# A change to a kernel

A Trainium2 kernel in raw Bass. Each change is traced through the code before it is run; then its result is given, and at the end why.

## The inputs

From the reference program:

~~~python
D_MODEL = 1024
BATCH = 1
SEQ = 512
DEPTH = 2
DEC_BATCH = 8
DEC_SEQ = 4
PAST_LEN = 4096
PAGE_SIZE = 128
MIX_WIDTH = D_MODEL
H_GLA = 4
DV_GLA = (MIX_WIDTH // 2) // H_GLA
DK_GLA = DV_GLA // 2
GATE_RANK = 16
GATE_TEMP = 16.0
H_RET = 4
DK_RET = (MIX_WIDTH // 2) // H_RET
DV_RET = DK_RET
D_FF = ((8 * D_MODEL // 3 + 127) // 128) * 128
CHUNK = 64
ROPE_BASE = 10000.0
EPS = 1e-6
PROJ_SIZES = (H_GLA * DK_GLA, H_GLA * DK_GLA, H_GLA * DV_GLA, H_GLA * DV_GLA, GATE_RANK,
              H_RET * DK_RET, H_RET * DK_RET, H_RET * DV_RET, H_RET * DV_RET)
PROJ_COLS = sum(PROJ_SIZES)
kernel_name = "hymba_gla_retnet_macaron_step"
_drawn_inputs = setup_inputs
def setup_inputs(seed: int = 0) -> dict:
    key = jax.random.key(seed)
    ks = jax.random.split(key, 16)
    f = jnp.float32
    nrm = lambda k, shape, s: jax.random.normal(k, shape, f) * s
    return {
        "x_prompt": nrm(ks[0], (BATCH, SEQ, D_MODEL), 1.0),
        "x_sample": nrm(ks[1], (DEC_BATCH, DEC_SEQ, D_MODEL), 1.0),
        "state_gla": nrm(ks[2], (DEPTH, DEC_BATCH, H_GLA, DK_GLA, DV_GLA), 2.0),
        "state_ret": nrm(ks[3], (DEPTH, DEC_BATCH, H_RET, DK_RET, DV_RET), 2.0),
        "norm_g": 1.0 + nrm(ks[4], (DEPTH, 6, D_MODEL), 0.05),
        "w1_gu": nrm(ks[5], (DEPTH, D_MODEL, 2 * D_FF), D_MODEL ** -0.5),
        "w1_down": nrm(ks[6], (DEPTH, D_FF, D_MODEL), D_FF ** -0.5),
        "w2_gu": nrm(ks[7], (DEPTH, D_MODEL, 2 * D_FF), D_MODEL ** -0.5),
        "w2_down": nrm(ks[8], (DEPTH, D_FF, D_MODEL), D_FF ** -0.5),
        "w_in": nrm(ks[9], (DEPTH, D_MODEL, PROJ_COLS), D_MODEL ** -0.5),
        "w_a2": nrm(ks[10], (DEPTH, GATE_RANK, H_GLA * DK_GLA), GATE_RANK ** -0.5),
        "b_a": nrm(ks[11], (DEPTH, H_GLA * DK_GLA), 0.1),
        "gn_gla": 1.0 + nrm(ks[12], (DEPTH, H_GLA * DV_GLA), 0.05),
        "gn_ret": 1.0 + nrm(ks[13], (DEPTH, H_RET * DV_RET), 0.05),
        "w_out": nrm(ks[14], (DEPTH, MIX_WIDTH, D_MODEL), MIX_WIDTH ** -0.5),
    }
def setup_inputs(seed=0):
    import zlib
    import numpy as np
    out = dict(_drawn_inputs(seed))
    spreads = {}
    factors = {}
    for name, (base, spread) in spreads.items():
        noise = np.random.default_rng([zlib.crc32(name.encode()), seed]).standard_normal(out[name].shape)
        drawn = base * np.exp(spread * noise) if base else spread * noise
        out[name] = __import__('jax').numpy.asarray(drawn.astype(out[name].dtype))
    for name, factor in factors.items():
        out[name] = (out[name] * factor).astype(out[name].dtype)
    return out
~~~

## The kernel

This version passes the check below. Parts that the changes do not touch are left out, as marked.

~~~python
from contextlib import ExitStack
import concourse.bass as bass
from concourse import mybir
F32 = mybir.dt.float32
F32R = mybir.dt.float32r
U8 = mybir.dt.uint8
ALU = mybir.AluOpType
ACT = mybir.ActivationFunctionType
AX = mybir.AxisListType
P = 128
EPS = 1e-6
LN_EXP = "natural_log_exp_and_others"
GATE_TEMP = 16.0
SPLIT_SLOTS = 4
UNITS = 4
UNIT_KT = 8
CH = 128
LEVELS = (64, 32, 16, 8, 4, 2, 1)
X_PARTS = 4
class Signal:
    def __init__(self, sem, per_layer):
        self.sem, self.per = sem, per_layer
    def at(self, l, i):
        return l * self.per + (i + 1)
def const_layout(HR, T, TS, NS):
    cols, at = {}, 0
# ... lines 27 to 32 left out
def trunk_kernel(nc, x_prompt, x_sample, state_gla, state_ret, norm_g, w1_gu, w1_down, w2_gu, w2_down,
                 w_in, w_a2, b_a, gn_gla, gn_ret, w_out, consts, masks,
                 y_prompt, y_sample, gla_p, ret_p, gla_s, ret_s, gammas):
    DEPTH, NS, HG, DKG, DV = state_gla.shape
    HR, DKR = state_ret.shape[2:4]
    TP, D = x_prompt.shape[1:]
    DS = x_sample.shape[1]
    TS = NS * DS
    T = TP + TS
    HALF = T // 2
    TA = 2 * CH
    TOK = (slice(0, TA), slice(TA, T))
    KD = D // P
    KP = KD // 2
    FF = w1_down.shape[1]
    KF = FF // P
    GR = w_a2.shape[1]
    NCH = TP // CH
    HA = HG + HR
    QT = HG * DKG // P
    NN = norm_g.shape[1]
    DOWN_KT = [(KF + UNITS - 1 - u) // UNITS for u in range(UNITS)]
    FULL_KT = [KD] * UNITS
    HELD_UNITS = (0, 1, 2)
    HELD = sum(DOWN_KT[u] for u in HELD_UNITS)
    cc, _ = const_layout(HR, T, TS, NS)
# ... lines 59 to 69 left out
    IN_GROUPS = (("qk_a", 0), ("q_r", RET_Q), ("k_r", RET_K), ("v_a", GLA_V), ("v_r", RET_V),
                 ("g_a", GLA_G), ("g_r", RET_G))
    NIN = 1 + UNITS * len(IN_GROUPS)
    UP_GROUPS, DOWN_GROUPS, OUT_GROUPS = KF // 2, KD, KD // UNITS
    UP = (0, UP_GROUPS + DOWN_GROUPS + len(IN_GROUPS) + OUT_GROUPS)
    DOWN = (UP[0] + UP_GROUPS, UP[1] + UP_GROUPS)
    WIN = DOWN[0] + DOWN_GROUPS
    WOUT = WIN + len(IN_GROUPS)
    GROUPS = DOWN[1] + DOWN_GROUPS
    NL = len(LEVELS)
# ... lines 80 to 88 left out
    ROT0 = 1 + UNITS
    V_LAST = 5 * UNITS
    G0 = V_LAST + 1
    S = NCH
    QUADS = P // TS
    KR, KG = HR * P, QT * P
    IN_ORDER = (1, 2, 3, 0) + tuple(range(4, NIN))
    IN_BANK = [6, 0, 2, 4] + [2 * (t % 2) for t in range(4, NIN)]
# ... lines 97 to 107 stand in the diff
            return ctx.enter_context(nc.sbuf_tensor(name, shape, dt))
        def sem(name):
            return ctx.enter_context(nc.semaphore(name))
        def sig(name, per_layer):
            return Signal(sem(name), per_layer)
        def overlay(*tensors):
            out = []
            with ExitStack() as place:
                for name, shape, dt in tensors:
                    out.append(place.enter_context(nc.sbuf_tensor(name, shape, dt)))
            return out
        x = sb("x", [P, KD, T])
        raw = sb("raw", [P, UNITS, UNIT_KT, P])
        w_hi = sb("w_hi", [P, SPLIT_SLOTS, UNIT_KT // 2, P], F32R)
        w_lo = sb("w_lo", [P, SPLIT_SLOTS, UNIT_KT // 2, P], F32R)
        cst = sb("cst", [P, consts.shape[1]])
# ... lines 124 to 135 left out
        _, held = overlay(("ahead_of_held", [P, KD * T], F32), ("held", [P, HELD, 2, P], F32R))
# ... lines 137 to 140 left out
        _, v_spread, k_spread = overlay(
# ... lines 142 to 160 left out
        v_tok, k_tok, a_ret, s_ret, o_tok, rms, v_ret_s = overlay(
            ("v_tok", [P, 2, HA, P], F32),
            ("k_tok", [P, HR * P + QT * P], F32),
            ("a_ret", [P, HR, CH], F32),
            ("s_ret", [P, 2, HR, DV], F32),
            ("o_tok", [P, HA, P], F32), ("rms", [P, 2, HA], F32), ("v_ret_s", [TS, HR, P], F32))
        v_rows, = overlay(("v_rows", [P, 2, HA, P], F32R))
        _, y_out, o_lo, o_hi = overlay(("ahead_of_v_t", [P, 7 * QT * T + QT * HALF], F32), ("y_out", [P, KD, T], F32),
# ... lines 169 to 175 stand in the diff
        QW = NS * TS
        q_gla_s = acc[:, 0:QT * QW].rearrange("p (q t) -> p q t", t=QW)
        q_ret_s = v_tok[:, 0].rearrange("p h v -> p (h v)")[:, 0:HR * QW].rearrange("p (h t) -> p h t", t=QW)
        def v_by_batch(i):
            return v_rows[:, (i + 1) % 2].rearrange("p h v -> p (h v)")[:, 0:NS * DV].rearrange("p (b v) -> p b v", b=NS)
        ps = ctx.enter_context(nc.psum_tensor("ps", [P, 8, 512], F32))
        ps_row = ps.rearrange("p b c -> p (b c)")
        def pair(i):
            at = 2 * i * 512 + 512 - TA
            return ps_row[:, at:at + T]
        def bank_part(bank, a):
            return ps[:, bank, 512 - TA:512] if a == 0 else ps[:, bank + 1, 0:T - TA]
        def c(name, parts=P):
            a, b = cc[name]
            return cst[0:parts, a:b]
        ident, ones, eps = c("ident"), c("ones"), c("eps")
# ... lines 192 to 199 left out
        raw_ready = [sem(f"raw_ready{i}") for i in range(UNITS)]
# ... lines 201 to 203 left out
        split_used = [sem(f"split_used{i}") for i in range(SPLIT_SLOTS)]
        x_turned = sem("x_turned")
        s_zeroed = sem("s_zeroed")
        w_a2_loaded, a_loaded = sem("w_a2_loaded"), sem("a_loaded")
# ... lines 208 to 213 stand in the diff
        acc_step = sig("acc_step", 3 * (KD - 2))
        post_sum, post_log, post_ready = sig("post_sum", 3 * 2), sig("post_log", 3 * 2), sig("post_ready", 3 * 2)
        x_ready = sig("x_ready", 3 * 2 * KP)
        y_scaled = sig("y_scaled", 3 * 2 * KP)
        gate_scaled, up_scaled = sig("gate_scaled", 2 * KF), sig("up_scaled", 2 * KF)
        gate_silu, h_prod = sig("gate_silu", 2 * KF), sig("h_prod", 2 * KF)
        hh_ready, h_ready = sig("hh_ready", 2 * KF), sig("h_ready", 2 * KF)
        in_read = sig("in_read", NIN)
        z_ready, z_abs, z_min = sig("z_ready", 1), sig("z_abs", 1), sig("z_min", 1)
        z_exp, z_ln, log_gate, b_ready = sig("z_exp", 1), sig("z_ln", 1), sig("log_gate", 1), sig("b_ready", 1)
        swapped, rot_parts, rotated = sig("swapped", 2 * HR), sig("rot_parts", 2 * HR), sig("rotated", 2 * HR)
        silu_done = sig("silu_done", HA)
        diff_ready, exp_ready, prod_ready = sig("diff_ready", NL + 1), sig("exp_ready", NL + 2), sig("prod_ready", NL + 2)
# ... lines 227 to 240 left out
        v_masked, s_delta, s_updated = sig("v_masked", HA), sig("s_delta", HA), sig("s_updated", HA)
# ... lines 242 to 251 left out
        def wait(eng, signal, l, i):
            eng.wait_ge(signal.sem, signal.at(l, i))
        def split_slot(u, half):
            return 2 * (u % 2) + half
        def half_units(kt):
            return (0, 0, (kt + 1) // 2), (1, (kt + 1) // 2, kt // 2)
        UNIT_ORDER = tuple((u, half) for u in range(UNITS) for half in range(2))
        PAIR_ORDER = ((0, 0), (1, 0), (0, 1), (1, 1)) + UNIT_ORDER[4:]
        def wait_unit(eng, g, u):
            eng.wait_ge(split_used[split_slot(u, 1)], 2 * g + (u // 2 + 2))
        def wait_in_tile(eng, l, t):
            wait_unit(eng, l * GROUPS + (WIN + (t - 1) // UNITS), (t - 1) % UNITS)
        def y_buf(q):
            return y_out if q == 1 else y
# ... lines 266 to 272 stand in the diff
            else:
                eng.wait_ge(x_ready.sem, X0 + (l * 3 + q - 1) * 2 * KP + a * KP + k // 2 + 1)
        def weight_place(u, half, k0, n, keep, third=False):
            if third:
                return w_third[:, k0:k0 + n, 0, :], w_third[:, k0:k0 + n, 1, :]
            if keep:
                at = sum(DOWN_KT[:u]) + k0
                return held[:, at:at + n, 0, :], held[:, at:at + n, 1, :]
            s = split_slot(u, half)
            return w_hi[:, s, 0:n, :], w_lo[:, s, 0:n, :]
# ... lines 283 to 291 left out
        def _(sp):
            sp.dma_start(cst[:, 0:cc["cos"][0]], consts[:, 0:cc["cos"][0]]).then_inc(loaded, 16)
# ... lines 294 to 297 left out
            def unit(g, u, rows, kt):
                sp.wait_ge(split_ready[split_slot(u, 1)], 2 * g + (u // 2 + 1))
                sp.sem_inc(units_issued, 1)
                sp.dma_start(raw[:, u, 0:kt, :], rows.rearrange("(k p) m -> p k m", p=P)).then_inc(raw_ready[u], 16)
            def k_parts(g, w, l, cols, kts):
                k0 = 0
# ... lines 304 to 338 left out
            sp.dma_start(y_sample.rearrange("b t d -> (b t) d"), y_tok[0:TS, NCH, :]).then_inc(stored, 16)
            sp.wait_ge(stored, 4 * 16)
        @block.gpsimd
        def _(pool):
# ... lines 343 to 345 left out
            def group(g, kts, order=UNIT_ORDER, keep=(), first=False):
                for i, (u, half) in enumerate(order):
                    _, k0, n = half_units(kts[u])[half]
                    hi, lo = weight_place(u, half, k0, n, u in keep, first and u == 2)
                    pool.wait_ge(hi_split, g * (2 * UNITS) + (i + 1))
                    pool.tensor_tensor(lo, raw[:, u, k0:k0 + n, :], hi.bitcast(F32), ALU.subtract)\
                        .then_inc(split_ready[split_slot(u, half)], 1)
# ... lines 353 to 358 left out
            def mask_queries(l):
                pool.wait_ge(tables_loaded, 16)
                wait(pool, o_ready, l, NCH - 2)
# ... lines 362 to 366 left out
                for n, src, dst in ((QT, q_dec, q_gla_s), (HR, q_r, q_ret_s)):
                    for b0, nb in ((0, NS - 1), (NS - 1, 1)):
                        t0, at, step_ = TP + b0 * DS, b0 * (TS + DS), (TS + DS if nb > 1 else DS)
# ... lines 370 to 395 left out
        def _(pe):
            for s in range(SPLIT_SLOTS):
                pe.sem_inc(split_used[s], 1)
            def wait_split(g, u, half):
                pe.wait_ge(split_ready[split_slot(u, half)], 2 * g + (u // 2 + 3))
            def products(wh, wl, hi, lo, kx, bank, start, stop, parts=(0, 1)):
                for n, (w, v) in enumerate(((wh, hi), (wh, lo), (wl, hi))):
                    for a in parts:
                        mm = pe.matmul(bank_part(bank, a), w, v[:, kx, TOK[a]], start=(start and n == 0),
                                       stop=(stop and n == 2))
                return mm
            def unit(g, u, kt, hi, lo, k0, bank, first, last, before_k=None, halves=(0, 1)):
                for half, h0, n in half_units(kt):
                    if half not in halves:
                        continue
                    s = split_slot(u, half)
                    wait_split(g, u, half)
                    for k in range(n):
                        if before_k:
# ... lines 415 to 423 stand in the diff
                    mm = pe.matmul(bank_part(6, a), ones, x_sq[:, 0, TOK[a]], start=True, stop=True)
                mm.then_inc(pre_sum.sem, 1)
            def up_chunk(g, par):
                for j in range(2):
                    unit(g, 2 * par + j, KD, xs_hi, xs_lo, 0, 4 * par + 2 * j, True, True)
            def first_three(l, q, g0):
                for a in range(2):
                    for half, k0, n in half_units(KD):
# ... lines 432 to 434 left out
                        for k in range(n):
                            wait(pe, xs_ready, l, (q * 2 + a) * KD + k0 + k)
                            for j in range(2):
# ... lines 438 to 440 left out
                                if a == 1 and k == n - 1:
                                    mm.then_inc(split_used[s], 1)
                            if a == 0 and k0 + k == 1 and (l, q) in STATS_BEHIND:
                                post_stats(*STATS_BEHIND[l, q], 1)
                    for half, k0, n in half_units(KD):
                        if a == 0:
                            wait_split(g0, 2, half)
                        for k in range(n):
                            mm = products(w_third[:, k0 + k, 0, :], w_third[:, k0 + k, 1, :], xs_hi, xs_lo, k0 + k, 4,
                                          k0 + k == 0, k0 + k == KD - 1, parts=(a,))
                        if a == 1:
# ... lines 452 to 459 stand in the diff
                unit(g0, 3, KD, xs_hi, xs_lo, 0, 6, True, True)
                with pe.Fori(1, UP_GROUPS) as i:
                    for par in range(2):
# ... lines 463 to 465 left out
                def down_tile(m, par, before_k=None):
                    k0 = 0
                    for u in range(UNITS):
                        unit(l * GROUPS + DOWN[f] + m, u, DOWN_KT[u], h_hi, h_lo, k0, 2 * par, u == 0, u == UNITS - 1,
# ... lines 470 to 473 left out
                with pe.Fori(1, DOWN_GROUPS // 2 - 1) as i:
                    for par in range(2):
                        pe.wait_ge(y_read.sem, l * y_read.per + i * 2 + (2 * f * (KD + 1) + par - 1))
                        down_tile(i * 2 + par, par)
                wait(pe, y_read, l, 2 * f * (KD + 1) + KD - 4)
                down_tile(KD - 2, 0)
                wait(pe, y_read, l, 2 * f * (KD + 1) + KD - 3)
                last_down_tile(l, f)
            def last_down_tile(l, f):
                g = l * GROUPS + DOWN[f] + KD - 1
                starts = [sum(DOWN_KT[:u]) for u in range(UNITS)]
                for a, order in ((0, (0, 1, 2, 3)), (1, (3, 0, 1, 2))):
                    for u in order:
                        for half, h0, n in half_units(DOWN_KT[u]):
# ... lines 488 to 491 left out
                            for k in range(n):
# ... lines 493 to 495 left out
                                if k == n - 1 and a == (0 if u in HELD_UNITS else 1):
                                    mm.then_inc(split_used[s], 1)
# ... lines 498 to 503 left out
            def post_stats(l, q, a):
                wait(pe, acc_step, l, q * (KD - 2) + KD - 3)
                pe.matmul(bank_part(4, a), ones, acc[:, TOK[a]], start=True, stop=False)
                wait(pe, y_sq, l, q * (KD + 1) + KD - 1 + a)
                pe.matmul(bank_part(4, a), ones, sq[:, (KD - 1) % 2, TOK[a]], start=False, stop=True)\
                    .then_inc(post_sum.sem, 1)
# ... lines 510 to 523 left out
            def gate_logits(l):
                wait(pe, in_read, l, 3)
                pe.wait_ge(w_a2_loaded, l * 32 + 32)
                for q in range(QT):
                    for a in range(2):
                        mm = pe.matmul(bank_part(4 + 2 * q, a), w_a2_sb[:, q * P:(q + 1) * P],
                                       tmp[0:2 * GR, 0, TOK[a]], start=True, stop=True)
                mm.then_inc(z_ready.sem, 1)
            def level_scores(l, n):
                m = LEVELS[n]
                wait(pe, prod_ready, l, 2 + n)
                if n == 0:
                    wait(pe, z_min, l, 0)
                if n >= 2:
# ... lines 538 to 561 stand in the diff
            def turn(l, c_):
                t0, b0 = c_ * CH, BANK0[c_]
                if c_ == 0:
                    wait(pe, in_read, l, V_LAST)
                    wait(pe, rotated, l, 2 * HR - 1)
                    wait(pe, scores_taken, l, NL + 1)
                elif c_ == 1:
                    wait(pe, o_normed, l, 0)
                elif c_ == 2:
# ... lines 571 to 582 left out
            def turn_sample(l, part):
                b0 = BANK0[S]
                if part == 0:
                    wait(pe, rows_spread, l, 0)
                    wait(pe, o_normed, l, NCH - 2)
                else:
                    wait(pe, o_gated, l, NCH - 3)
# ... lines 590 to 594 left out
            def scores(l, c_):
                t0, n, b0 = c_ * CH, (TS if c_ == S else CH), BANK0[c_]
                if c_ == S:
                    b0 = BANK0[NCH - 1] + 1
                    wait(pe, state_ready, l, NCH - 1)
# ... lines 600 to 611 left out
                for h in range(HG):
                    q, p = h // 2, h % 2
                    at = (HR + q) * P + p * DKG
# ... lines 615 to 656 left out
            def out_sample(l, heads):
# ... lines 658 to 672 left out
                for b in range(NS):
                    for h in heads:
                        if h < HG:
                            rows = slice(h % 2 * DKG, (h % 2 + 1) * DKG)
                            queries, state = q_gla_s[rows, h // 2, b * TS:(b + 1) * TS], gla_state[rows, h // 2, b, :]
                        else:
                            queries, state = q_ret_s[:, h - HG, b * TS:(b + 1) * TS], ret_state[:, h - HG, b, :]
# ... lines 680 to 682 left out
            def sample_delta(l, i):
                h = UPDATE_ORDER[i]
                wait(pe, v_masked, l, i)
                if i == 0:
                    wait(pe, k_low, l, 0)
                if i >= 2:
                    wait(pe, s_updated, l, i - 2)
                else:
                    wait(pe, o_gated, l, S - 1)
                tile = HR + h // 2 if h < HG else h - HG
                keys = k_split[:, tile * P:(tile + 1) * P]
                for a in range(2):
                    mm = pe.matmul(ps[:, 2 * (i % 2) + a, :], keys,
                                   v_by_batch(i)[:, a * NS // 2:(a + 1) * NS // 2, :], start=True, stop=True)
                mm.then_inc(s_delta.sem, 1)
# ... lines 698 to 722 left out
            def first_out_pair(l):
                g = l * GROUPS + WOUT
                for half, k0, n in half_units(KD):
                    for j in range(2):
                        wait_split(g, j, half)
                    for k in range(n):
                        if k0 + k == BACK_S_AT:
                            back(l, S)
                        wait(pe, ol_ready, l, k0 + k)
                        for j in range(2):
                            s = split_slot(j, half)
                            products(w_hi[:, s, k, :], w_lo[:, s, k, :], o_hi, o_lo, k0 + k, 4 + 2 * j, k0 + k == 0,
                                     k0 + k == KD - 1, parts=(0,))
                for j in range(2):
                    for half, k0, n in half_units(KD):
                        s = split_slot(j, half)
                        for k in range(n):
                            wait(pe, ol_ready, l, 2 * HA + k0 + k)
                            mm = products(w_hi[:, s, k, :], w_lo[:, s, k, :], o_hi, o_lo, k0 + k, 4 + 2 * j, k0 + k == 0,
                                          k0 + k == KD - 1, parts=(1,))
# ... lines 743 to 759 stand in the diff
                mm = pe.transpose(ps[:, 4, d * TS:(d + 1) * TS], x_tok[0:TS, NCH, d * P:(d + 1) * P], ident[0:TS, 0:TS])
            mm.then_inc(x_turned, 1)
            for d in range(KD):
                if d % (KD // X_PARTS) == 0:
# ... lines 764 to 768 left out
                for c_ in range(NCH):
# ... lines 770 to 799 left out
            for a in range(2):
                if a:
                    wait(pe, post_log, DEPTH - 1, 5)
                else:
                    wait(pe, y_read, DEPTH - 1, 3 * (KD + 1) - 1)
                for d in range(KD):
                    wait_x(pe, DEPTH, 0, a, d)
# ... lines 807 to 816 left out
        def _(act):
# ... lines 818 to 827 left out
            def post_root(l, q, a):
                wait(act, post_sum, l, 2 * q + a)
                root(acc[:, TOK[a]], bank_part(4, a), 2 * q + a, post_log, post_ready, l)
            def split_high(g, u, kts, halves_of=(0, 1), keep=False, third=False):
                for half in halves_of:
                    if half == 0:
                        act.wait_ge(raw_ready[u], g * 16 + 16)
                    _, k0, n = half_units(kts[u])[half]
                    if not keep and not third:
                        act.wait_ge(split_used[split_slot(u, half)], 2 * g + (u // 2 + 1))
                    hi, _ = weight_place(u, half, k0, n, keep, third)
                    act.activation(hi, raw[:, u, k0:k0 + n, :], ACT.Copy).then_inc(hi_split, 1)
# ... lines 840 to 846 left out
            def pre_norm(l, q, first=0):
# ... lines 848 to 852 left out
                if l == 0 and q == 0:
                    act.dma_start(cst[:, cc["cos"][0]:], consts[:, cc["cos"][0]:]).then_inc(tables_loaded, 16)
# ... lines 855 to 871 left out
            def up_pair(l, f, i, next_kts):
                for par in range(2):
                    at = l * gate_scaled.per + i * 2 + (f * KF + par + 1)
                    act.wait_ge(gate_scaled.sem, at)
                    act.activation(tmp[:, 0, :], tmp[:, 0, :], ACT.Silu).then_inc(gate_silu.sem, 1)
                    act.wait_ge(h_prod.sem, at)
# ... lines 878 to 885 left out
            def first_units(l, q, units):
                if q == 2 and l == DEPTH - 1:
                    return
                g = first_group(l + q // 2, (q + 1) % 3)
                for u, half in units:
                    split_high(g, u, FULL_KT, (half,))
# ... lines 892 to 902 left out
            def evict(l, q, m, cols=slice(0, T)):
                tile = pair((2 if q == 1 else 0) + m % 2)[:, cols]
                if m >= 2:
                    wait(act, acc_step, l, q * (KD - 2) + max(m - 2, 1) - 1)
                act.activation(sq[:, m % 2, cols], tile, ACT.Square).then_inc(y_sq.sem, 1)
                act.activation(y_buf(q)[:, m, cols], tile, ACT.Copy, scale=post_gain(l, q, m))\
                    .then_inc(y_read.sem, 1)
            def post_norm(l, q, g0, last_unit, after_tile=None):
# ... lines 911 to 915 left out
                for m in range(KD - 1):
                    split_before(l, q, g0, m)
                    wait_unit(act, *last_unit(g0, m))
                    evict(l, q, m)
                    split_behind(l, q, g0, m)
# ... lines 921 to 934 stand in the diff
                evict(l, q, KD - 1, TOK[0])
                first_units(l, q, UNIT_ORDER[2:4])
                post_root(l, q, 0)
                last = q == 2 and l == DEPTH - 1
# ... lines 939 to 942 left out
                evict(l, q, KD - 1, TOK[1])
# ... lines 944 to 988 left out
            def take_sample(l, part):
                wait(act, turned, l, S + part)
                bank = ps[:, BANK0[S] + part, :].rearrange("p (h v) -> p h v", v=DV)
                act.activation((v_gla_s, v_ret_s)[part][:, :, :], bank[0:TS], ACT.Copy)
                act.activation(v_split[:, HG * part:HG * part + HG, :], bank, ACT.Copy).then_inc(v_high.sem, 1)
# ... lines 994 to 997 left out
            def store_prompt_states(l):
                last = NCH - 1
                wait(act, state_ready, l, last)
                for p in range(2):
                    act.dma_start(gla_p[l, 0].rearrange("(q p) k v -> p k q v", p=2)[p],
                                  s_gla[p * DKG:(p + 1) * DKG, last % 2, p, :, :]).then_inc(states_stored, 16)
                act.dma_start(ret_p[l, 0].rearrange("h k v -> k h v"), s_ret[:, last % 2, :, :])\
                    .then_inc(states_stored, 16)
            def high_outputs(l, part):
                if part == 0:
                    wait(act, first_gated, l, 0)
                wait(act, o_gated, l, (0, NCH - 2, S - 1)[part])
                for h in range(HA):
# ... lines 1011 to 1019 stand in the diff
                    wait(act, s_updated, l, i)
                    act.dma_start(ret_s[l, :, h - HG].rearrange("b k v -> k b v"), ret_state[:, h - HG, :, :])\
                        .then_inc(states_stored, 16)
                elif h % 2:
                    wait(act, s_updated, l, i)
                    act.dma_start(gla_s[l, :, h - 1:h + 1].rearrange("b p k v -> (p k) b v"),
                                  gla_state[:, h // 2, :, :]).then_inc(states_stored, 16)
            act.preload_act_table_set(LN_EXP)
            act.dma_start(x_tok[0:TS, NCH, :], x_sample.rearrange("b t d -> (b t) d")).then_inc(loaded, 16)
# ... lines 1029 to 1040 left out
            for l in range(DEPTH):
# ... lines 1042 to 1053 left out
                act.activation(e_buf[:, :, :], e_buf[:, :, :], ACT.Exp, scale=-1.0).then_inc(z_exp.sem, 1)
                wait(act, z_exp, l, 0)
                act.activation(e_buf[:, :, :], e_buf[:, :, :], ACT.Ln, bias=ones[:, 0:1]).then_inc(z_ln.sem, 1)
# ... lines 1057 to 1111 left out
            act.activation(y_tok[0:TS, NCH, 0:W], ps[0:TS, 0, :], ACT.Copy).then_inc(y_copied, 1)
            act.wait_ge(states_stored, DEPTH * STATE_DMAS)
        @block.vector
        def _(dve):
# ... lines 1116 to 1129 left out
            def up(l, f):
                with dve.Fori(0, UP_GROUPS) as i:
                    for par in range(2):
                        at = l * gate_scaled.per + i * 2 + (f * KF + par + 1)
                        wait(dve, pre_ready, l, 2 * f)
                        wait_unit(dve, l * GROUPS + UP[f] + i, 2 * par + 1)
# ... lines 1136 to 1139 left out
                        dve.wait_ge(gate_silu.sem, at)
                        dve.wait_ge(up_scaled.sem, at)
                        dve.tensor_tensor(tmp[:, 0, :], tmp[:, 0, :], tmp[:, 1, :], ALU.mult).then_inc(h_prod.sem, 1)
                        dve.wait_ge(hh_ready.sem, at)
# ... lines 1144 to 1146 left out
                        dve.wait_ge(h_ready.sem, at)
# ... lines 1148 to 1155 left out
            def residual(l, q, pre=None):
# ... lines 1157 to 1159 left out
                for a in range(2):
                    n = TOK[a].stop - TOK[a].start
                    wait(dve, post_ready, l, 2 * q + a)
                    def scale_y(j):
                        yj = y_buf(q)[:, 2 * j:2 * j + 2, TOK[a]]
                        dve.tensor_tensor(yj, yj, acc[:, TOK[a]].rearrange("p (k t) -> p k t", k=1).broadcast_to([P, 2, n]),
                                          ALU.mult).then_inc(y_scaled.sem, 1)
                    def add_y(j):
                        wait(dve, y_scaled, l, (2 * q + a) * KP + j)
                        xj = x[:, 2 * j:2 * j + 2, TOK[a]]
                        dve.tensor_tensor(xj, xj, y_buf(q)[:, 2 * j:2 * j + 2, TOK[a]], ALU.add).then_inc(x_ready.sem, 1)
# ... lines 1171 to 1182 left out
            def take_tile(l, t):
# ... lines 1184 to 1188 left out
                if t == 0:
                    dve.tensor_tensor(tmp[0:2 * GR, 0, :], src[0:2 * GR], r[0:2 * GR], ALU.mult).then_inc(in_read.sem, 1)
# ... lines 1191 to 1195 left out
                dve.scalar_tensor_tensor(out=out[:, i, :], in0=src, scalar=scale, in1=r, op0=ALU.mult,
                                         op1=ALU.mult).then_inc(in_read.sem, 1)
            def rotate(l, n):
# ... lines 1199 to 1202 left out
                dve.scalar_tensor_tensor(out=buf[:, n % HR, :], in0=buf[:, n % HR, :], scalar=scale, in1=cos,
                                         op0=ALU.mult, op1=ALU.mult).then_inc(rot_parts.sem, 1)
                wait(dve, rot_parts, l, n)
                dve.tensor_tensor(buf[:, n % HR, :], buf[:, n % HR, :], tmp[:, 1, :], ALU.add).then_inc(rotated.sem, 1)
            def by_block(buf, w, m):
                return buf[:, :, 0:w].rearrange("p q (n h m) -> p q n h m", h=2, m=m)
            def exponents(l, s):
                if s == "q":
                    return
                wait(dve, prod_ready, l, STEPS.index(s) - 1)
# ... lines 1213 to 1225 left out
            def products(l, s):
                queries, keys = qk_a[:, 0:QT, :], qk_a[:, QT:2 * QT, :]
                j = STEPS.index(s)
                wait(dve, exp_ready, l, j)
                if s == "q":
                    dve.tensor_copy(chunk_decay[:, :, 0:NCH], e_buf[:, :, CH - 1:TP:CH])
                    dve.tensor_copy(chunk_decay[:, :, NCH:NCH + NS], e_buf[:, :, TP + DS - 1:T:DS])
                    dve.tensor_tensor(q_dec[:, :, :], queries, e_buf[:, :, :], ALU.mult).then_inc(prod_ready.sem, 1)
                elif s == "k":
                    dve.tensor_tensor(k_dec[:, :, :], keys, e_buf[:, :, :], ALU.mult).then_inc(prod_ready.sem, 1)
                else:
                    m = LEVELS[s]
                    w = T if m < DS else TP
                    if s:
                        wait(dve, scores_ready, l, s - 1)
# ... lines 1241 to 1252 stand in the diff
                if n == 0:
                    wait(dve, a_zeroed, l, 0)
                for p in range(2):
                    if n < NL:
                        m = LEVELS[n]
                        mask = msk[:, n * (CH // 2):(n + 1) * (CH // 2)]
                        nb = CH // (2 * m)
# ... lines 1260 to 1277 stand in the diff
                            o = dve.copy_predicated(a_gla[:, p, :, hh, :], mask.broadcast_to([P, NCH, CH]),
                                                    ps[:, 4 + 2 * p + hh, :].rearrange("p (c t) -> p c t", t=CH))
                    else:
                        mask = msk[0:TS, NL * (CH // 2):NL * (CH // 2) + TS].rearrange("p (x t) -> p x t", x=1)
# ... lines 1282 to 1306 left out
            def decay_scores(l, c_):
                t0 = c_ * CH
                wait(dve, ret_scores, l, c_)
                if c_ == S:
                    dve.tensor_tensor(a_ret_s.rearrange("p h t -> p (h t)"), ps[0:TS, BANK0[NCH - 1] + 1, 0:HR * TS],
                                      c("decay_mask_s", TS), ALU.mult).then_inc(a_ret_ready.sem, 1)
                else:
                    if c_:
                        wait(dve, o_ready, l, c_ - 1)
                    dve.tensor_tensor(a_ret.rearrange("p h t -> p (h t)"), ps[:, BANK0[c_], :], c("decay_mask"),
                                      ALU.mult).then_inc(a_ret_ready.sem, 1)
# ... lines 1318 to 1321 left out
            def update_states(l, c_):
# ... lines 1323 to 1328 left out
                for q in range(QT):
                    delta = ps[:, b0 + 3, (QT + q) * DV:(QT + q + 1) * DV]
                    for p in range(2):
                        rows = slice(p * DKG, (p + 1) * DKG)
# ... lines 1333 to 1364 left out
            def gate_outputs(l, c_):
                t0, n = c_ * CH, TS if c_ == S else CH
                wait(dve, silu_done, l, HA - 1)
# ... lines 1368 to 1380 left out
            def low_outputs(l, part):
                for h in range(HA):
                    wait(dve, oh_ready, l, part * HA + h)
# ... lines 1384 to 1386 left out
            def mask_values(l, i):
# ... lines 1388 to 1390 left out
                dve.tensor_tensor(v_by_batch(i), v_split[:, h:h + 1, :].bitcast(F32).broadcast_to([P, NS, DV]),
                                  c("batch_mask").rearrange("p (b x) -> p b x", x=1).broadcast_to([P, NS, DV]),
                                  ALU.mult).then_inc(v_masked.sem, 1)
            def update_sample_state(l, i):
# ... lines 1395 to 1397 left out
                if h < HG:
                    rows, q = slice(h % 2 * DKG, (h % 2 + 1) * DKG), h // 2
# ... lines 1400 to 1408 left out
                o.then_inc(s_updated.sem, 1)
# ... lines 1410 to 1424 left out
            dve.tensor_copy(x[:, :, TP:T], ps[:, 4, 0:KD * TS].rearrange("p (d t) -> p d t", t=TS)).then_inc(x_ready.sem, 1)
            for d in range(KD):
                dve.wait_ge(x_turned, d + 2)
                dve.tensor_copy(x[:, d, 0:TP], ps[:, TURN_BANKS[d % 3], :]).then_inc(x_ready.sem, 1)
# ... lines 1429 to 1445 left out
            for l in range(DEPTH):
# ... lines 1447 to 1450 left out
                for t in IN_ORDER:
# ... lines 1452 to 1463 left out
                    if t == UNITS:
                        wait(dve, z_abs, l, 0)
                        for q in range(QT):
                            o = dve.tensor_scalar(k_lvl[:, q, :], pair(2 + q), vecs[:, bass.ds(l * QT + (V_BA + q), 1)], 0.0,
# ... lines 1468 to 1474 stand in the diff
                        wait(dve, z_min, l, 0)
                        dve.tensor_tensor(k_lvl[:, :, :], k_lvl[:, :, :], e_buf[:, :, :], ALU.subtract)\
                           .then_inc(log_gate.sem, 1)
                        wait(dve, log_gate, l, 0)
                        for q in range(QT):
                            o = dve.tensor_tensor_scan(b_cum[:, q, :], c("scan_keep"), k_lvl[:, q, :], 0.0, ALU.mult, ALU.add)
# ... lines 1481 to 1487 left out
                    if t == DIAG_SLOT:
                        wait(dve, prod_ready, l, NL + 1)
# ... lines 1490 to 1521 left out
                mask_values(l, 1)
                for i in range(2):
                    update_sample_state(l, i)
# ... lines 1525 to 1531 stand in the diff
                residual(l, 1, pre=(l, 2))
                up(l, 1)
                for m in range(KD):
                    add_squares(l, 2, m)
                residual(l, 2, pre=(l + 1, 0) if l + 1 < DEPTH else None)
            dve.wait_ge(y_turned, 4)
            for c_ in range(NCH // 2, NCH):
                dve.tensor_copy(y_tok[:, c_, W:2 * W], ps[:, 2 * c_ + 1, :]).then_inc(y_copied_dve, 1)
            dve.wait_ge(y_turned, 5)
            dve.tensor_copy(y_tok[0:TS, NCH, W:2 * W], ps[0:TS, 2, :]).then_inc(y_copied_dve, 1)
# ... lines 1542 to 1545 left out
def _tables(np, HR, DKR, TP, NS, DS):
    TS = NS * DS
    T = TP + TS
# ... lines 1549 to 1555 left out
    half = DKR // 2
# ... lines 1557 to 1578 left out
    parts = []
# ... lines 1580 to 1582 left out
    parts.append(np.eye(CH, dtype=bool))
    return tab, np.concatenate(parts, 1).astype(np.float32), [float(g) for g in gam]
def kernel(**inputs):
# ... lines 1586 to 1592 left out
    DEPTH, NS, HG, DKG, DV = given["state_gla"].shape
    HR, DKR = given["state_ret"].shape[2:4]
    B, TP, D = given["x_prompt"].shape
    DS = given["x_sample"].shape[1]
# ... lines 1597 to 1607 left out
~~~

## The check

Each version is built for the chip and then run in the instruction-level simulator with its race detector on. The run must end, and the outputs must be finite and agree with the reference within bounds. A version can fail by a data race, a semaphore race, a deadlock, NaN or inf, wrong values, a read of memory that it has not written, or a refusal by the build. The simulator fills memory that was never written with NaN and refuses most reads of bytes that still belong to an earlier tile.

## Change 1, to the kernel above

~~~diff
--- before.py
+++ after.py
@@ -97,11 +97,12 @@
     IN_SLOT_STEPS = {23: ("turn", 0), 24: ("scores", 0), 25: ("out", 0), 26: ("turn", 1)}
     HALF_STEPS = {"out": ("squares", "root"), "scores": ("scores", "state")}
     TURN_BANKS = (7, 4, 5)
-    WARM_UP, WARM_NORM = 7, 2
+    WARM_UP, WARM_OUT = 7, 5
     assert NCH == 4
     BANK0 = (4, 4, 0, 4, 0)
     BACK_BANKS = ((2, 3), (5, 7), (1, 3), (5, 7), (1, 3))
     BACK_S_AT = 6
+    DELTAS_BEHIND = {1: (0, 1), 2: (2, 3), 3: (4,), 4: (5,), 5: (6,), 6: (7,)}
     UPDATE_ORDER = tuple(range(HG, HA)) + tuple(range(HG))
     with ExitStack() as ctx:
         def sb(name, shape, dt=F32):
@@ -169,7 +170,7 @@
                                        ("o_lo", [P, HA, T], F32R), ("o_hi", [P, HA, T], F32R))
         assert KD == HA == 2 * HR
         _, x_sq = overlay(("ahead_of_g_t", [P, (7 * QT + HA) * T + QT * HALF], F32), ("x_sq", [P, KD, T], F32))
-        _, q_lvl = overlay(("ahead_of_g_t2", [P, (7 * QT + HA) * T + QT * HALF], F32), ("q_lvl", [P, QT, 2, HALF], F32))
+        _, q_lvl = overlay(("ahead_of_g_t2", [P, (7 * QT + HA) * T + QT * HALF], F32), ("q_lvl", [P, QT, HALF], F32))
         _, w_third = overlay(("ahead_of_a_gla", [P, (7 * QT + 2 * HA + 2 * HR) * T + QT * HALF], F32),
                              ("w_third", [P, UNIT_KT, 2, P], F32R))
         sb("h_place", [P, 2 * KF * T])
@@ -208,6 +209,7 @@
         a_high, a_split, a_done = sig("a_high", 1), sig("a_split", 1), sig("a_done", 1)
         xh_ready, xs_ready = sig("xh_ready", 3 * 2 * KD), sig("xs_ready", 3 * 2 * KD)
         xsq_ready, xsq_step, pre_sum = sig("xsq_ready", 3 * KP), sig("xsq_step", 3 * KP), sig("pre_sum", 3)
+        out_part_done = sig("out_part_done", 1)
         part_done, held_used = sig("part_done", 2), sig("held_used", 2 * len(HELD_UNITS))
         pre_log, pre_ready = sig("pre_log", 3), sig("pre_ready", 3)
         y_sq, y_read = sig("y_sq", 3 * (KD + 1)), sig("y_read", 3 * (KD + 1))
@@ -266,7 +268,7 @@
         held_ends = [sum(DOWN_KT[:u + 1]) * 2 * P for u in HELD_UNITS]
         needs = [min(n for n, end in enumerate(held_ends) if end >= min((k + 1) * T, held_ends[-1])) for k in range(KD)]
         HELD_PLACE = {k: n for k, n in enumerate(needs) if k == 0 or n != needs[k - 1]}
-        STATS_BEHIND = {(l, q): (l, 0) if q else (l - 1, 2) for l in range(DEPTH) for q in range(2) if l or q}
+        STATS_BEHIND = {(l, q): (l, q - 1) if q else (l - 1, 2) for l in range(DEPTH) for q in range(3) if l or q}
         def wait_x(eng, l, q, a, k):
             if l == 0 and q == 0:
                 eng.wait_ge(x_ready.sem, k + 2)
@@ -415,9 +417,9 @@
                             before_k(k0 + h0 + k)
                         mm = products(w_hi[:, s, k, :], w_lo[:, s, k, :], hi, lo, k0 + h0 + k, bank, first and h0 + k == 0, last and h0 + k == kt - 1)
                     mm.then_inc(split_used[s], 1)
-            def keep_clock_up(n):
+            def keep_clock_up(n, bank):
                 for _ in range(n):
-                    pe.matmul(ps[:, 6, 0:2 * P], ones, cst[:, 0:2 * P], start=True, stop=True)
+                    pe.matmul(ps[:, bank, 0:2 * P], ones, cst[:, 0:2 * P], start=True, stop=True)
             def pre_stats(l, q):
                 wait(pe, xsq_step, l, q * KP + KP - 1)
                 for a in range(2):
@@ -452,8 +454,11 @@
                             mm.then_inc(split_used[split_slot(2, half)], 1)
             def ffn(l, f):
                 g0 = l * GROUPS + UP[f]
-                if l == 0 or f == 1:
-                    keep_clock_up(WARM_UP)
+                if f == 1:
+                    wait(pe, s_updated, l, HA - 1)
+                    keep_clock_up(WARM_OUT, 0)
+                elif l == 0:
+                    keep_clock_up(WARM_UP, 6)
                 first_three(l, 2 * f, g0)
                 pre_stats(l, 2 * f)
                 wait(pe, pre_log, l, 2 * f)
@@ -538,24 +543,28 @@
                     wait(pe, scores_taken, l, n - 1 if LEVELS[n - 1] < DS else n - 2)
                 for c_ in range(NCH):
                     for hh in range(QT):
-                        at = (c_ % 2 * QT + hh) * CH
-                        mm = pe.matmul(ps[:, 4 + 2 * (n % 2) + c_ // 2, at:at + CH].rearrange("p (a t) -> p a t", a=2),
-                                       k_lvl[:, hh, c_ * CH:(c_ + 1) * CH],
-                                       q_lvl[:, hh, :, c_ * CH // 2:(c_ + 1) * CH // 2], start=True, stop=True)
+                        at = (c_ * QT + hh) * (CH // 2)
+                        for p in range(2):
+                            rows = slice(p * DKG, (p + 1) * DKG)
+                            mm = pe.matmul(ps[:, 4 + 2 * (n % 2) + p, at:at + CH // 2],
+                                           k_lvl[rows, hh, c_ * CH:(c_ + 1) * CH],
+                                           q_lvl[rows, hh, c_ * CH // 2:(c_ + 1) * CH // 2], start=True, stop=True)
                 if m < DS:
                     wait(pe, scores_taken, l, n - 1)
                     pe.sem_inc(sample_begun, 1)
                     for hh in range(QT):
-                        mm = pe.matmul(ps[0:TS, 4 + 2 * ((n + 1) % 2), hh * TS:(hh + 1) * TS].rearrange("p (a t) -> p a t", a=2),
-                                       k_lvl[:, hh, TP:T], q_lvl[:, hh, :, TP // 2:HALF], start=True, stop=True)
+                        for p in range(2):
+                            rows = slice(p * DKG, (p + 1) * DKG)
+                            mm = pe.matmul(ps[0:TS, 4 + 2 * ((n + 1) % 2) + p, hh * TS // 2:(hh + 1) * TS // 2],
+                                           k_lvl[rows, hh, TP:T], q_lvl[rows, hh, TP // 2:HALF], start=True, stop=True)
                 mm.then_inc(scores_ready.sem, 1)
             def diagonal_scores(l, sample):
                 wait(pe, diag_prod, l, 0)
                 wait(pe, scores_taken, l, NL if sample else NL - 1)
                 pe.sem_inc(sample_begun, 1)
                 t0, t1, n = (TP, T, TS) if sample else (0, TP, P)
-                for p in range(2):
-                    for hh in range(QT):
+                for hh in range(QT):
+                    for p in range(2):
                         mm = pe.matmul(ps[0:n, 4 + 2 * p + hh, 0:t1 - t0], ones[p * DKG:(p + 1) * DKG, 0:n],
                                        e_buf[p * DKG:(p + 1) * DKG, hh, t0:t1], start=True, stop=True)
                 mm.then_inc(scores_ready.sem, 1)
@@ -743,17 +752,31 @@
                         mm.then_inc(split_used[s], 1)
             def out_projection(l):
                 first_out_pair(l)
-                sample_delta(l, 0)
-                sample_delta(l, 1)
-                for m in range(2, KD):
-                    wait(pe, y_read, l, (KD + 1) + m - 2)
-                    unit(l * GROUPS + (WOUT + m // UNITS), m % UNITS, KD, o_hi, o_lo, 0, 4 + 2 * (m % 2), True, True)
-                    for i in range(m, m + 1) if m < KD - 2 else range(HA - 2, HA) if m == KD - 2 else ():
+                for m in range(1, KD - 1):
+                    if m > 1:
+                        wait(pe, y_read, l, (KD + 1) + m - 2)
+                        unit(l * GROUPS + (WOUT + m // UNITS), m % UNITS, KD, o_hi, o_lo, 0, 4 + 2 * (m % 2), True, True)
+                    for i in DELTAS_BEHIND[m]:
                         sample_delta(l, i)
-                wait(pe, y_read, l, (KD + 1) + KD - 2)
+                wait(pe, y_read, l, (KD + 1) + KD - 3)
+                last_out_tile(l)
+            def last_out_tile(l):
+                g, u = l * GROUPS + (WOUT + (KD - 1) // UNITS), (KD - 1) % UNITS
                 for a in range(2):
-                    post_stats(l, 1, a)
-                keep_clock_up(WARM_NORM)
+                    for half, k0, n in half_units(KD):
+                        s = split_slot(u, half)
+                        if a == 0:
+                            wait_split(g, u, half)
+                        for k in range(n):
+                            mm = products(w_hi[:, s, k, :], w_lo[:, s, k, :], o_hi, o_lo, k0 + k, 6, k0 + k == 0,
+                                          k0 + k == KD - 1, parts=(a,))
+                        if a == 1:
+                            mm.then_inc(split_used[s], 1)
+                            if half == 0:
+                                wait(pe, y_read, l, (KD + 1) + KD - 2)
+                                post_stats(l, 1, 0)
+                    if a == 0:
+                        mm.then_inc(out_part_done.sem, 1)
             pe.wait_ge(loaded, LOADS)
             pe.transpose(ps[:, 5, 0:NV], vec_rows[0:NV, :], ident[0:NV, 0:NV]).then_inc(vec_turned, 1)
             for d in range(KD):
@@ -921,14 +944,15 @@
                     if after_tile:
                         after_tile(l, m)
                 if q == 1:
-                    first_units(l, q, UNIT_ORDER[0:3])
+                    first_units(l, q, UNIT_ORDER[0:2])
+                    after_tile(l, KD - 1)
+                    wait(act, out_part_done, l, 0)
+                    evict(l, q, KD - 1, TOK[0])
+                    post_root(l, q, 0)
+                    first_units(l, q, UNIT_ORDER[2:3])
                     wait_unit(act, *last_unit(g0, KD - 1))
-                    for a in range(2):
-                        evict(l, q, KD - 1, TOK[a])
+                    evict(l, q, KD - 1, TOK[1])
                     first_units(l, q, UNIT_ORDER[3:4])
-                    after_tile(l, KD - 1)
-                    for a in range(2):
-                        post_root(l, q, a)
                     return
                 first_units(l, q, UNIT_ORDER[0:2])
                 wait(act, part_done, l, q // 2)
@@ -1011,9 +1035,8 @@
                     act.activation(o_hi[:, h, CONV[part]], v_t[:, h, CONV[part]], ACT.Copy, scale=head_gain(l, h))\
                         .then_inc(oh_ready.sem, 1)
             def store_behind(l, m):
-                for i in range(m - 1, m if m < KD - 1 else HA):
-                    if i >= 0:
-                        store_sample_state(l, i)
+                for i in DELTAS_BEHIND.get(m - 1, ()):
+                    store_sample_state(l, i)
             def store_sample_state(l, i):
                 h = UPDATE_ORDER[i]
                 if h >= HG:
@@ -1241,12 +1264,9 @@
                     else:
                         wait(dve, a_zeroed, l, 0)
                     dve.tensor_tensor(k_lvl[:, :, 0:w], keys[:, :, 0:w], e_buf[:, :, 0:w], ALU.mult)
-                    for p in range(2):
-                        rows = slice(p * DKG, (p + 1) * DKG)
-                        o = dve.tensor_tensor(q_lvl[rows, :, p, 0:w // 2].rearrange("p q (n m) -> p q n m", m=m),
-                                              by_block(queries, w, m)[rows, :, :, 1, :],
-                                              by_block(e_buf, w, m)[rows, :, :, 1, :], ALU.mult)
-                    o.then_inc(prod_ready.sem, 1)
+                    dve.tensor_tensor(q_lvl[:, :, 0:w // 2].rearrange("p q (n m) -> p q n m", m=m),
+                                      by_block(queries, w, m)[:, :, :, 1, :],
+                                      by_block(e_buf, w, m)[:, :, :, 1, :], ALU.mult).then_inc(prod_ready.sem, 1)
             def take_scores(l, n):
                 ahead_of_wait(dve)
                 wait(dve, scores_ready, l, n)
@@ -1260,18 +1280,15 @@
                         o = dve.copy_predicated(
                             a_gla[:, p].rearrange("p c x (n h m) -> p (c x) n h m", h=2, m=m)[:, :, :, 1, :],
                             mask.rearrange("p (x n m) -> p x n m", x=1, m=m).broadcast_to([P, 2 * NCH, nb, m]),
-                            ps[:, 4 + 2 * (n % 2):6 + 2 * (n % 2), :]
-                            .rearrange("p a (x h t) -> p (a x) h t", h=2, t=CH // 2)[:, :, p, :]
-                            .rearrange("p x (n m) -> p x n m", m=m))
+                            ps[:, 4 + 2 * (n % 2) + p, :].rearrange("p (x n m) -> p x n m", x=2 * NCH, m=m))
                         if m < DS:
                             nb = TS // (2 * m)
                             o = dve.copy_predicated(
                                 a_gla_s[:, p].rearrange("p x (n h m) -> p x n h m", h=2, m=m)[:, :, :, 1, :],
                                 mask[0:TS, 0:TS // 2].rearrange("p (x n m) -> p x n m", x=1, m=m)
                                 .broadcast_to([TS, 2, nb, m]),
-                                ps[0:TS, 4 + 2 * ((n + 1) % 2), 0:QT * TS]
-                                .rearrange("p (x h t) -> p x h t", h=2, t=TS // 2)[:, :, p, :]
-                                .rearrange("p x (n m) -> p x n m", m=m))
+                                ps[0:TS, 4 + 2 * ((n + 1) % 2) + p, 0:QT * TS // 2]
+                                .rearrange("p (x n m) -> p x n m", x=QT, m=m))
                     elif n == NL:
                         mask = msk[:, NL * (CH // 2):NL * (CH // 2) + CH].rearrange("p (x t) -> p x t", x=1)
                         for hh in range(QT):
@@ -1468,7 +1485,6 @@
                                                   ALU.add, ALU.min)
                         o.then_inc(z_min.sem, 1)
                         dve.memset(a_gla.rearrange("p a c x t -> p (a c x t)"), 0.0)
-                        dve.memset(q_lvl.rearrange("p q a t -> p (q a t)"), 0.0)
                         dve.memset(a_gla_s.rearrange("p a x t -> p (a x t)"), 0.0).then_inc(a_zeroed.sem, 1)
                     if t == SCAN_SLOT:
                         wait(dve, z_ln, l, 0)
@@ -1525,7 +1541,7 @@
                     mask_values(l, i + 2)
                 for m in range(KD):
                     add_squares(l, 1, m)
-                    for i in range(m, m + 1) if 2 <= m < KD - 2 else range(HA - 2, HA) if m == KD - 2 else ():
+                    for i in DELTAS_BEHIND.get(m, ()) if m > 1 else ():
                         update_sample_state(l, i)
                         if i + 2 < HA:
                             mask_values(l, i + 2)
~~~

### Trace

1. The hunks, in order.
   - Constants: `WARM_NORM` becomes `WARM_OUT = 5`; new table `DELTAS_BEHIND`.
   - `q_lvl` shrinks to [P, QT, HALF].
   - New signal `out_part_done`, one per layer.
   - `STATS_BEHIND` gains (l, 2) -> (l, 1).
   - `keep_clock_up` takes a bank; `ffn` f == 1 waits for `s_updated` HA-1 and warms bank 0.
   - `level_scores`: 64-row matmuls, bank chosen by p, for prompt and sample; `diagonal_scores` loop order changes.
   - `out_projection`: deltas follow the table; tile 7 becomes `last_out_tile`, in two token parts; `post_stats(l, 1, 0)` moves inside.
   - ACT `post_norm` q == 1: new order, with only `post_root(l, 1, 0)` in it.
   - `store_behind`: table lookup at m-1.
   - DVE: one `q_lvl` write, new PSUM views in `take_scores`, `q_lvl` memset removed, updates by the table.

2. Sizes: HG=4, QT=2, HA=8, TP=512, TS=32, T=544, HALF=272, KD=8, DS=4, NL=7. `q_lvl` writes `0:w // 2`: 256 columns for m >= 4 and 272 for m = 2, 1. PE reads c*64..(c+1)*64, and 256:272 only under `m < DS`. Is a byte read unwritten after the memset is gone? All 128 partitions of every column read are written in that level. The first level still waits for `a_zeroed`, whose increment stays on the `a_gla_s` memset. The region is `x_sq`'s; its PE reader finished before the `rstd_pre` that scales the in-projection's results existed.

3. Operands: `k_lvl[rows]` and `q_lvl[rows]` both start at partition 0 or 64 with 64 rows, a legal row tile. `at = (c_ * QT + hh) * 64` goes 0, 64, ..., 448, filling one bank. DVE reads `x=2 * NCH` = 8 blocks, index c*2+hh, which matches `p (c x) n h m` of `a_gla[:, p]`. For m=64, nb=1; for m=1, nb=64; each gives 64 columns. Sample: hh*16, width 16, read as x=2 over 32 columns, nb = 8 or 16. Shapes agree. The zero half formerly removed the other head's contribution; now the rows do, so the products are the same.

4. Can two row tiles meet in one bank? The Trainium skill's PSUM page says different row tiles writing one bank x quadrant collide. Prompt: bank 4+2*(n%2)+p, so p=0 writes 4 or 6 and p=1 writes 5 or 7. Sample: 4+2*((n+1)%2)+p, split again by p. Diagonal: 4+2p+hh gives order 4, 6, 5, 7; p=0 owns 4, 5 and p=1 owns 6, 7. Bank 5 changes row tile between level 6 and the diagonal, but `wait(pe, scores_taken, l, NL - 1)` lies between.

5. Reuse against DVE reads: n=5 writes banks 6, 7 after `scores_taken` 3 (LEVELS[4]=4 is not below 4); level 3 used 6, 7. Its sample writes 4, 5 after taken 4. n=6 writes 4, 5 after taken 5, then sample 6, 7 also after taken 5. The added sample bank 4+..+1 belongs to the pair already waited for. n=0 waits for `z_min`, covering the logits in 4..7. No opening.

6. Deltas. PE: after the pair 0, 1; after m=2: 2, 3; m=3: 4; m=4: 5; m=5: 6; m=6: 7. DVE: before its loop updates 0, 1 and masks 2, 3; m=2 updates 2, masks 4, updates 3, masks 5; m=3: 4, mask 6; m=4: 5, mask 7; m=5: 6; m=6: 7. Does delta 3 wait on something later? It needs `v_masked` 3 and `s_updated` 1, both before the DVE loop. Delta 4 at m=3 needs updated 2 and masked 4, from DVE m=2, fed by deltas 2 and 3 already issued. Delta 7 needs updated 5 and masked 7, from m=4. No cycle.

7. Stores: `store_behind` m=2 gives 0, 1; m=3 gives 2, 3; then 4, 5, 6; m=7 gives 7. All eight once, so the `states_stored` total stands. At m=7 ACT waits for `s_updated` 7; DVE reaches it after `add_squares(l, 1, 6)`, whose tile ACT evicted, and PE issued delta 7 before `last_out_tile`.

8. `last_out_tile`: the wait is y_read index 9+5=14, tile 5, the last user of banks 6, 7. Part 0 goes to bank 6 columns 256:512; `out_part_done` rises on its last matmul. ACT evicts `TOK[0]`, exactly bank 6, while PE writes bank 7. Disjoint banks. Part 1 half 0 frees slot 2, then PE waits y_read index 15 (tile 6, banks 4, 5) and runs `post_stats(l, 1, 0)` in bank 4; y_sq index 16 is the `TOK[0]` evict. ACT reaches that without needing part 1, since `first_units` [0:2] use slots 0, 1, last read by tile 6. `post_root(l, 1, 0)` then gets its sum; unit (1,0) takes slot 2, already freed. `wait_unit` for unit 3 needs slot 3, incremented after part 1 half 1. One increment per slot, counts kept.

9. Residual part 0 can now start while PE still reads `o_hi`, `o_lo` for part 1. What aliases these? In units of T, `y_out` lies at 15..23, `o_lo` at 23..31, `o_hi` at 31..39; `x_sq` also starts at 23, on `o_lo`. Does an `x_sq` write come early? `xsq_ready` counts KP per q, not per part, so a square pair appears to cover all T and need part 1 of x, behind `post_ready` part 1. ACT issues that root after evicting `TOK[1]`, which waits for PE. `w_third` starts at 39, past `o_hi`. `y_out` and `x` writes touch only `TOK[0]`. The `xs_hi`/`xs_lo` placement is left out; `held`, read together with `h_hi`, suggests a place outside `h_place`, though that is not printed.

10. Part 1 statistics: `first_three(l, 2, ...)` now calls `post_stats(l, 1, 1)` after k=1 of part 0. Bank 5's last reader was tile 6's eviction, already waited for; acc[TOK[1]] and sq slot 1 are intact, because `post_root(l, 1, 0)` writes only acc[TOK[0]]. Third-unit writes to bank 4 follow `xs_ready` part 0, hence the root's read; those to bank 5 follow part 1. The matching ACT `post_root(l, 1, 1)` would sit in lines left out of `pre_norm`. The table already served q=0 and q=1 there with no printed call, so a table-driven call is plausible but unseen.

11. Warm-up: bank 0's last DVE reads are the update of delta 6, before `s_updated` 7, which PE waits for. `first_three` then restarts the bank. In layer 0, f=0 keeps bank 6. The wait cannot hang, as step 7 shows.

12. Weighing: no printed line gives a fault. The riskiest new access is `last_out_tile` part 1 reading `o_lo`/`o_hi` while the residual of part 0 runs; it is closed by `evict(l, q, KD - 1, TOK[1])` after `wait_unit`, which holds back everything needing part 1. Remaining doubt lies in the unseen `pre_norm` lines (a hang if the root is missing) and the unseen `xs` placement (a race). The forecast is a pass.

Verdict before the run: it passes the check (chance of passing: 80 in 100).

### Result

The version passed the check.

## Why change 1 passed

A near version failed with a data race:

~~~text
PsumBankConflict: PSUM bank conflict (core 0): PE WRITE(ps) and the earlier Activation READ(ps) both use PSUM bank 6, partitions 0-31, and nothing orders them: the earlier instruction is Activation instruction #478 and engine PE is only synchronized with Activation instructions through #477.
Prior Instruction I-12567 : ACT Activation out=[dt.float32@y_out_set+3808:[[4352, 128], [1, 256]]] in=[dt.float32@ps_set+3328:[[4096, 128], [1, 256]], 0, dt.float32@vecs_set+31:[[116, 128], [1, 1]], 0] func=ActivationFunctionType.Copy  update:S[y_read]++1
[cut]
~~~

From that version to this one:

~~~diff
--- before.py
+++ after.py
@@ -418,7 +418,7 @@
                         mm = products(w_hi[:, s, k, :], w_lo[:, s, k, :], hi, lo, k0 + h0 + k, bank, first and h0 + k == 0, last and h0 + k == kt - 1)
                     mm.then_inc(split_used[s], 1)
-            def keep_clock_up(n):
+            def keep_clock_up(n, bank):
                 for _ in range(n):
-                    pe.matmul(ps[:, 6, 0:2 * P], ones, cst[:, 0:2 * P], start=True, stop=True)
+                    pe.matmul(ps[:, bank, 0:2 * P], ones, cst[:, 0:2 * P], start=True, stop=True)
             def pre_stats(l, q):
                 wait(pe, xsq_step, l, q * KP + KP - 1)
@@ -455,6 +455,9 @@
             def ffn(l, f):
                 g0 = l * GROUPS + UP[f]
-                if l == 0 or f == 1:
-                    keep_clock_up(WARM_OUT if f else WARM_UP)
+                if f == 1:
+                    wait(pe, s_updated, l, HA - 1)
+                    keep_clock_up(WARM_OUT, 0)
+                elif l == 0:
+                    keep_clock_up(WARM_UP, 6)
                 first_three(l, 2 * f, g0)
                 pre_stats(l, 2 * f)
~~~

The easiest break is the clock warm-up that opens `ffn(l, 1)`. In the near version it wrote `ps[:, 6, 0:2 * P]` with no new wait. The Activation read in the message starts at 3328 = 6*512 + 256, 256 columns, and its output at 3808 = 7*544. That is the `Copy` in `evict(l, q, KD - 1, TOK[0])`.

PE's last tie to that evict is `post_stats(l, 1, 0)`, which waits for `y_sq`. The `Square` raises `y_sq`, so it is likely #477; the `Copy` is #478 and raises `y_read`, which PE does not await there. The columns are disjoint, but the PSUM page's rule, which the message applies, goes by bank and quadrant.

The old kernel also warmed bank 6. It was safe because `post_stats(l, 1, 1)` came first, and its `y_sq` is raised behind that `Copy` on the in-order ACT queue.

This version moves the part 1 statistics into `first_three`, so it warms bank 0 with `keep_clock_up(WARM_OUT, 0)`. Bank 0 last held delta 6, since `2 * (i % 2) + a` is 0 for i = 6. `wait(pe, s_updated, l, HA - 1)` covers DVE's read of it.

On a chip. No chip run of this version is shown, and a pass in the simulator leaves that open.

The trace in hindsight. The forecast was right. Step 11 decided it: it closes bank 0 with the `s_updated` 7 wait. It never asks why bank 6 had to be left, though step 8 had PE waiting only for `y_sq` index 16, which leaves the `Copy` open. Step 12 names the `o_lo`/`o_hi` reads as the riskiest access instead.

Step 4 leaves out that bank 6 also changes row tile, from the level 6 sample scores to the diagonal; the same `scores_taken` wait covers it.

Steps 9 and 10 rest on left-out lines: the `xs` placement, the writer of `x_sq` and the call of `post_root(l, 1, 1)`. The pass settles, for the simulator, that no hang or reported race comes from them.

To carry over. When a statistics matmul is moved away from a warm-up matmul, check which read of the warm-up's PSUM bank its wait had covered. A semaphore raised by the first of two reads of a bank does not cover the second, even at disjoint columns.
